# Two-layer multi-mixer transformer block with a capacity-limited mixture of experts

A Trainium2 kernel in Tile, and a series of changes to it. Each change is traced through the code, then its result is given.

The kernel runs two layers over 512 tokens held feature-major in `X`: normalisation, several mixers, an output projection, then a 16-expert MoE. Weights stream through `issue` and `take` into 8 KiB tiles of the `slab` pool, scratch lives in `wk`, constants in `con`, and every PSUM tile is one of eight banks of `psp`. Routing gives each token a position `posm` in its expert's list; positions below `cap` are gathered by one-hot matmuls and scattered back into `X`. Tokens at or beyond `cap` are counted into `flag`, and a pass under `tc.If(rv > 0)` loops over the experts to add them. Semaphores come from the tracked reads and writes of each tile, and a tile's slot is released after all its accessors.

## The inputs

The reference program's inputs, by name, type and shape:

~~~text
x: float32 [1, 256, 1024]
c: float32 [1, 1024]
ctx: float32 [1, 256, 1024]
c_ctx: float32 [1024]
ada_w: float32 [2, 1024, 6144]
ada_b: float32 [2, 6144]
norm_mix: float32 [2, 1024]
norm_ffn: float32 [2, 1024]
w_in: float32 [2, 1024, 3584]
hgrn_lb_logits: float32 [2, 2, 256]
hgrn_norm: float32 [2, 256]
conv_w: float32 [2, 3, 256]
ret_decay_logit: float32 [2, 2, 4]
ret_norm: float32 [2, 256]
q_norm: float32 [2, 64]
k_norm: float32 [2, 64]
w_out: float32 [2, 1024, 1024]
router_group_w: float32 [2, 1024, 4]
router_group_b: float32 [2, 4]
router_expert_w: float32 [2, 1024, 16]
router_expert_b: float32 [2, 16]
expert_w_gate: float32 [2, 16, 1024, 512]
expert_w_up: float32 [2, 16, 1024, 512]
expert_w_down: float32 [2, 16, 512, 1024]
~~~

## The kernel

This version passes the check below. Parts that the changes do not touch are left out, as marked.

~~~python
from contextlib import ExitStack
import numpy as np
import concourse.bass as bass
import concourse.tile as tile
from concourse import mybir
from concourse.bass import ds
F32 = mybir.dt.float32
F32R = mybir.dt.float32r
BF16 = mybir.dt.bfloat16
I32 = mybir.dt.int32
U8 = mybir.dt.uint8
AF = mybir.ActivationFunctionType
OP = mybir.AluOpType
AX = mybir.AxisListType
D = 1024
NX = 256
NT = 512
DEPTH = 2
KT = D // 128
NE = 16
DE = 512
EPS = 1e-6
BLOCKS = (3, 2)
NSLAB = 19
V_ADAB, V_NMIX, V_NFFN, V_LB, V_HN, V_RN, V_CONV = 0, 48, 56, 64, 72, 74, 76
V_ROUT, V_QN, V_KN, V_DEC, V_RB = 82, 338, 402, 466, 474
V_END = 494
C_ID, C_BONE, C_SEL1, C_COS, C_SIN = 0, 128, 256, 384, 448
C_SEL20, C_PAR, C_REV4, C_SLOT, C_TRI, C_MEAN = 512, 532, 534, 538, 634, 762
C_LEV = 794
C_END = 922
def host_consts():
    p = np.arange(128)
    c = np.zeros((128, C_END), np.float32)
    c[:, C_ID:C_ID + 128] = np.eye(128)
    c[:, C_BONE:C_BONE + 128] = (p[:, None] // 64 == p[None, :] // 64) / 64.0
    c[:, C_SEL1:C_SEL1 + 128] = (p[:, None] % 32 == 0)
    inv = (10000.0 ** (-np.arange(16, dtype=np.float32) / np.float32(16))).astype(np.float32)
    for ch in range(2):
        t = np.arange(128) + ch * 128
        row, col = (t // 64).astype(np.float32), (t % 64).astype(np.float32)
        ang = np.concatenate([row[:, None] * inv, col[:, None] * inv], -1).astype(np.float32)
        c[:, C_COS + 32 * ch:C_COS + 32 * ch + 32] = np.cos(ang)
        c[:, C_SIN + 32 * ch:C_SIN + 32 * ch + 32] = np.sin(ang)
    c[:, C_SEL20:C_SEL20 + 20] = (p[:, None] % 32 == np.arange(20)[None, :])
    c[:64, C_PAR + 1] = 1.0
    c[64:, C_PAR] = 1.0
    c[:, C_REV4:C_REV4 + 4] = [4, 3, 2, 1]
    c[:, C_SLOT:C_SLOT + 96] = np.arange(96)
    c[:, C_TRI:C_TRI + 128] = p[:, None] < p[None, :]
    c[:, C_MEAN:C_MEAN + 32] = 1.0 / D
    x = p[:, None] ^ p[None, :]
    c[:, C_LEV:C_LEV + 128] = np.where(x > 0, np.floor(np.log2(np.maximum(x, 1))), -1)
    return c
def build(tc, xT, cT, vec, cst, ada, w_in, w_out, wg, wu, wd, outT, es, dbg=None, blocks=BLOCKS):
    nc = tc.nc
    dbg = dbg or {}
    V, S, G, T = nc.vector, nc.scalar, nc.gpsimd, nc.tensor
    con = es.enter_context(tc.tile_pool(name="con", bufs=1))
    slab = es.enter_context(tc.tile_pool(name="slab", bufs=NSLAB))
    wk = es.enter_context(tc.tile_pool(name="wk", bufs=2))
    psp = es.enter_context(tc.tile_pool(name="ps", bufs=8, space=bass.MemoryType.PSUM))
    cnt = [0]
    def nm(s):
        cnt[0] += 1
        return f"{s}_{cnt[0]}"
    def sl(shape, dt=F32, name="s"):
        return slab.tile([128] + list(shape), dt, name=nm(name), tag="s")
    def ps(shape=(512,), name="ps"):
        return psp.tile([128] + list(shape), F32, name=nm(name), tag="ps")
    def wt(shape, tag, dt=F32, bufs=None):
        if tag == "t":
            return wk.tile([128, 516], F32, name=nm(tag), tag=tag, bufs=8)[:, :shape[0]]
        return wk.tile([128] + list(shape), dt, name=nm(tag), tag=tag, **({"bufs": bufs} if bufs else {}))
    def tap(name, ap, idx=None):
        if name in dbg:
            nc.scalar.dma_start(dbg[name] if idx is None else dbg[name][idx], ap)
    def mm(out, lhsT, rhs, start, stop, **kw):
        T.matmul(out, lhsT, rhs, start=start, stop=stop, **kw)
    def act(out, in_, f=AF.Copy, **kw):
        S.activation(out, in_, f, **kw)
    def tt(out, a, b, op, eng=V):
        eng.tensor_tensor(out, a, b, op=op)
    cs_raw = con.tile([128, KT, 2], F32, name="cs_raw")
    nc.scalar.dma_start(cs_raw, cT)
    cb = con.tile([128, C_END], F32, name="cb")
    vb = con.tile([128, DEPTH, V_END], F32, name="vb")
    mk = con.tile([128, 7, 128], U8, name="mk")
    nc.scalar.dma_start(vb, vec)
    nc.scalar.dma_start(cb, cst)
    for i in range(7):
        V.tensor_scalar(mk[:, i], cb[:, C_LEV:C_LEV + 128], float(i), None, op0=OP.is_equal)
    ident = cb[:, C_ID:C_ID + 128]
    bone = cb[:, C_BONE:C_BONE + 128]
    sel1 = cb[:, C_SEL1:C_SEL1 + 128]
    mean32 = cb[:, C_MEAN:C_MEAN + 32]
    par = cb[:, C_PAR:C_PAR + 2]
    epst = con.tile([128, 1], F32, name="epst")
    V.memset(epst, EPS)
    tri = con.tile([128, 128], BF16, name="tri")
    ones = con.tile([128, 128], BF16, name="ones")
    G.memset(ones, 1.0)
    onec = con.tile([128, 1], F32, name="onec")
    G.memset(onec, 1.0)
    csil = con.tile([128, KT, 32], F32, name="csil")
    G.memset(csil, 0.0)
    sg0 = con.tile([128, KT, 2], F32, name="sg0")
    act(sg0, cs_raw, AF.Sigmoid)
    tt(csil[:, :, 0:2], cs_raw, sg0, OP.mult)
    V.tensor_copy(tri, cb[:, C_TRI:C_TRI + 128])
    plan = []
    def add(src):
        plan.append(src)
    def add_layer_mix(l):
        for u in range(7):
            for h in range(2):
                add(w_in[l, u][:, 4 * h:4 * h + 4, :])
    def add_ada(l, us):
        for u in us:
            for h in range(2):
                add(ada[l, u][:, 4 * h:4 * h + 4, :])
    def add_out(l):
        for u in range(2):
            for h in range(2):
                add(w_out[l, u][:, 4 * h:4 * h + 4, :])
    def add_exp(l):
        for e in range(NE):
            for src in (wg, wu):
                r = src[l, e].rearrange("(p j) f -> p j f", j=8)
                for h in range(2):
                    add(r[:, 4 * h:4 * h + 4, :])
            r = wd[l, e].rearrange("(p j) d -> p j d", j=4)
            for h in range(2):
                add(r[:, 2 * h:2 * h + 2, :])
# ... lines 135 to 146 left out
    def issue(n):
        while issued[0] < min(n, len(plan)):
            i = issued[0]
            src = plan[i]
            t = sl(src.shape[1:], name="w")
            nc.sync.dma_start(t, src)
            tiles[i] = t
            issued[0] += 1
    def take():
        i = taken[0]
        issue(i + 1)
        issue(i + 1 + depth[0])
        taken[0] += 1
        return tiles.pop(i)
    mods = [con.tile([128, 48, 2], F32, name=f"mods{l}") for l in range(DEPTH)]
    def ada_unit(l, u):
        pm = ps(name="ada")
        for h in range(2):
            w = take()
            for kk in range(4):
                k = 4 * h + kk
                M = 32 if k == 0 else 2
                for c in range(4):
                    T.matmul(pm[32 * c:32 * c + M, 0:128], csil[:, k, 0:M], w[:, kk, c * 128:(c + 1) * 128],
                             start=(k == 0), stop=(k == 7), skip_group_check=True)
        sb = wt([128], "adas")
        act(sb, pm[:, 0:128])
        pt = ps(name="adaT")
        T.transpose(pt[:, 0:128], sb, ident)
        tt(mods[l][:, 4 * u:4 * u + 4, :], pt[:, 0:128].rearrange("p (c r) -> p c r", r=32)[:, :, 0:2],
           vb[:, l, V_ADAB + 4 * u:V_ADAB + 4 * u + 4][:, :, None].to_broadcast([128, 4, 2]), OP.add)
    def gains(l, scale_kind, vofs):
        a = con.tile([128, 8, 2], F32, name=nm("gain"))
        V.scalar_tensor_tensor(a, mods[l][:, 8 * scale_kind:8 * scale_kind + 8, :], 1.0,
                               vb[:, l, vofs:vofs + 8][:, :, None].to_broadcast([128, 8, 2]),
                               op0=OP.add, op1=OP.mult)
        return a
    def rms(X, n):
        pp = ps(name="ss")
        for j in range(8):
            sq = wt([512], "t")
            act(sq[:, :n], X(j)[:, :n], AF.Square)
            g = j % 4
            mm(pp[32 * g:32 * g + 32, :n], mean32, sq[:, :n], j < 4, j >= 4)
        part = wt([512], "t")
        act(part[:, :n], pp[:, :n])
        pb = ps(name="ssb")
        mm(pb[:, :n], sel1, part[:, :n], True, True)
        r = wt([512], "t")
        act(r[:, :n], pb[:, :n], AF.Sqrt, bias=epst)
        V.reciprocal(r[:, :n], r[:, :n])
        return r
    def modulated(X, r, gain, shift, j, n, out):
        xn = wt([512], "t")
        tt(xn[:, :n], X(j)[:, :n], r[:, :n], OP.mult)
        for s in range(n // NX):
            V.tensor_scalar(out[:, s * NX:(s + 1) * NX], xn[:, s * NX:(s + 1) * NX],
                            gain[:, j, s:s + 1], shift[:, j, s:s + 1], op0=OP.mult, op1=OP.add)
    def pair(tiles_):
        return lambda j: tiles_[j // 4][:, j % 4]
    def mixers(l, X):
        full = l == 0
        NQ = NT if full else NX
        NCQ = NQ // 128
# ... lines 211 to 213 left out
        shift = m[:, 0:8, :]
        r = rms(X, NT)
        hh = [sl([4, 512], F32R, "hxh") for _ in range(2)]
        hl = [sl([4, 512], F32R, "hxl") for _ in range(2)]
        for j in range(8):
            h = wt([512], "t")
            modulated(X, r, gain, shift, j, NT, h)
            act(hh[j // 4][:, j % 4], h)
            tt(hl[j // 4][:, j % 4], h, hh[j // 4][:, j % 4].bitcast(F32), OP.subtract)
        hxh, hxl = pair(hh), pair(hl)
        def project(groups):
            for h in range(2):
                w = take()
                for k2 in range(2):
                    whi = wt([2, 512], "whi", F32R, bufs=2)
                    wlo = wt([2, 512], "wlo", F32R, bufs=2)
                    src = w[:, 2 * k2:2 * k2 + 2, :]
                    act(whi, src)
                    tt(wlo, src, whi.bitcast(F32), OP.subtract, G)
                    for kk in range(2):
                        k = 4 * h + 2 * k2 + kk
# ... lines 235 to 251 left out
        def silu_of(dst, p, n):
            s = wt([512], "t")
            act(s[:, :n], p, AF.Sigmoid)
            tt(dst, p, s[:, :n], OP.mult)
# ... lines 256 to 259 left out
        Q = sl([4, NQ], name="Q")
# ... lines 261 to 264 left out
        VS = sl([2048], name="VS")
# ... lines 266 to 269 left out
        pz = [ps(name="pz") for _ in range(4)]
        project([(pz[c], 'f', c, NT) for c in range(4)])
        Fg = sl([4, 512], name="F")
        Kp = sl([4, 512], name="K")
        if not full:
            lb = con.tile([128, 2, 4], F32, name="lb")
            dl = con.tile([128, 4], F32, name="dl")
# ... lines 277 to 287 left out
        TT = sl([2048], name="T")
# ... lines 289 to 292 left out
        B = 2
        while B <= 128:
            n = 4 * (NT // B)
            tb[B] = TT[:, o:o + n].rearrange("p (h n) -> p h n", h=4)
            o += n
            B *= 2
        def a_diag(h, ap_of=None):
            base = Am[h // 2][:, h % 2]
            dims = [[512, NCQ // 2], [384, 2], [1, 128]]
            return bass.AP(tensor=base.tensor, offset=base.offset, ap=[list(base.ap[0])] + dims)
        def a_off(h):
            return Am[h // 2][:, h % 2].rearrange("p a b -> p (a b)")[:, 0:NCQ * 256].rearrange(
                "p (a r) -> p a r", r=512)[:, :, 128:384]
        def upd(dst, Bt, hs, B, fwd_hi, n0, n1):
            nb = (n1 - n0) // (2 * B)
            v = dst[:, hs, n0:n1].rearrange("p h (n two b) -> p h n two b", two=2, b=B)
            t = Bt[:, hs, n0 // B:n1 // B].rearrange("p h (n two) -> p h n two", two=2)
            for rows, hi in ((slice(0, 64), fwd_hi), (slice(64, 128), not fwd_hi)):
                x = v[rows, :, :, 1 if hi else 0, :]
                y = t[rows, :, :, 0 if hi else 1][:, :, :, None].to_broadcast([64, 2, nb, B])
                tt(x, x, y, OP.mult)
        def level(hp, i):
# ... lines 315 to 324 left out
            B = 1 << i
# ... lines 326 to 355 left out
        def head_out(hp, p, gofs, sg, kidx):
            sq = wt([512], "t")
            act(sq[:, :NQ], p, AF.Square)
            pm = ps(name="hn")
            mm(pm[:, :NQ], bone, sq[:, :NQ], True, True)
            rs = wt([512], "t")
            act(rs[:, :NQ], pm[:, :NQ], AF.Sqrt, bias=epst)
            V.reciprocal(rs[:, :NQ], rs[:, :NQ])
            V.scalar_tensor_tensor(rs[:, :NQ], p, vb[:, l, gofs + hp:gofs + hp + 1], rs[:, :NQ],
                                   op0=OP.mult, op1=OP.mult)
            tt(mx(kidx)[:, :NQ], rs[:, :NQ], sg, OP.mult)
# ... lines 367 to 412 left out
        QK = sl([3, 512], name="qkT")
# ... lines 414 to 420 left out
        for h in range(4):
            kv = h // 2
            rows = slice(64 * kv, 64 * kv + 64)
            PA = sl([6, 256], name="PT")
            PT, PC = PA[:, 0:4], PA[:, 4:6]
# ... lines 426 to 454 left out
        RQ = sl([4, 512], name="RQK")
        RK = RQ[:, 2:4]
# ... lines 457 to 463 left out
        RV = sl([2048], name="RV")
# ... lines 465 to 483 left out
        lgt = con.tile([128, 3, 8], F32, name=nm("lg"))
# ... lines 485 to 489 left out
        rel = wt([384], "t")
        G.iota(rel, pattern=[[1, 384]], base=-128, channel_multiplier=-1, allow_small_or_imprecise_dtypes=True)
        dd = sl([5, 384], name="dd")
        V.tensor_scalar(dd[:, 0], rel, 0.0, None, op0=OP.max)
        V.tensor_scalar(dd[:, 1], rel, -1.0, 0.0, op0=OP.mult, op1=OP.max)
        V.tensor_scalar(dd[:, 2], rel, 0.0, None, op0=OP.is_ge)
        V.tensor_scalar(dd[:, 3], rel, 0.0, None, op0=OP.is_le)
        ex = sl([4, 384], name="ex")
# ... lines 498 to 513 left out
        CB = sl([4, 512], name="convb")
        for c in range(2):
            act(CB[:, c, :NQ], pg[2 + c][:, :NQ])
        for hp in range(2):
            p = ps(name="ro")
            PR = {}
            for h in (2 * hp, 2 * hp + 1):
# ... lines 521 to 523 left out
                for sc in range(4):
                    n = NX if sc < 2 else NQ
                    pp = ps(name="rs")
                    mm(pp[:, :n], RK[rows, hp, 128 * sc:128 * sc + 128], RQ[rows, hp, :n], True, True)
                    off = 128 * (1 - sc % 2)
                    if sc < 2:
# ... lines 530 to 539 left out
            if full:
                for sc in (2, 3):
                    for h in (2 * hp, 2 * hp + 1):
                        o = slice(64 * (h % 2), 64 * (h % 2) + 64)
                        mm(p[o, NX:NT], Vr[:, sc, 64 * h:64 * h + 64], PR[h][sc][:, NX:NT], sc == 2, sc == 3)
            head_out(hp, p[:, :NQ], V_RN, sgr[:, hp], 4 + hp)
        pc = [ps(name="pc") for _ in range(4)]
        project([(pc[c][:, :NQ], 'f', c, NQ) for c in range(4)])
        ns = NQ // NX
        for c in range(2):
            cc = wt([512], "t")
            act(cc[:, :NQ], pc[c][:, :NQ])
            u = wt([516], "t").rearrange("p (s t) -> p s t", s=2)
            G.memset(u[:, :, 0:1], 0.0)
            G.memset(u[:, :, 257:258], 0.0)
            tt(u[:, :ns, 1:257], cc[:, :NQ].rearrange("p (s t) -> p s t", s=ns),
               pc[2 + c][:, :NQ].rearrange("p (s t) -> p s t", s=ns), OP.mult)
            y = wt([512], "t")
            yv = y[:, :NQ].rearrange("p (s t) -> p s t", s=ns)
            wv = [vb[:, l, V_CONV + 3 * c + t:V_CONV + 3 * c + t + 1] for t in range(3)]
# ... lines 560 to 567 left out
        for k in (6, 7, 0, 1, 4, 5, 2, 3):
            act(pair(mh)(k)[:, :NQ], mx(k)[:, :NQ])
            tt(pair(ml)(k)[:, :NQ], mx(k)[:, :NQ], pair(mh)(k)[:, :NQ].bitcast(F32), OP.subtract)
        return pair(mh), pair(ml)
    def out_proj(l, mh, ml, X, gate):
        NQ = NT if l == 0 else NX
        for u in range(2):
            pw = [ps(name="pw") for _ in range(4)]
            for h in range(2):
                w = take()
                for k2 in range(2):
                    whi = wt([2, 512], "whi", F32R, bufs=2)
                    wlo = wt([2, 512], "wlo", F32R, bufs=2)
                    src = w[:, 2 * k2:2 * k2 + 2, :]
                    act(whi, src)
                    tt(wlo, src, whi.bitcast(F32), OP.subtract, G)
                    for kk in range(2):
                        k = 4 * h + 2 * k2 + kk
# ... lines 586 to 590 left out
            for c in range(4):
                j = 4 * u + c
                for s in range(NQ // NX):
                    V.scalar_tensor_tensor(X(j)[:, NX * s:NX * s + NX], pw[c][:, NX * s:NX * s + NX],
                                           gate[:, j, s:s + 1], X(j)[:, NX * s:NX * s + NX],
                                           op0=OP.mult, op1=OP.add)
    def moe(l, X, gate):
        n = NT if l == 0 else NX
        nch = n // 128
        nb = blocks[l]
        cap = 32 * nb
        QS = 4 * cap
        gain = gains(l, 4, V_NFFN)
        shift = mods[l][:, 24:32, :]
        r = rms(X, n)
        H = [sl([4, n], name="H") for _ in range(2)]
# ... lines 607 to 612 left out
        for j in range(8):
            g = j % 4
            mm(pp[32 * g:32 * g + 32, :n], vb[:, l, V_ROUT + 32 * j:V_ROUT + 32 * j + 32], Hp(j), j < 4, j >= 4)
        part = wt([512], "t")
        act(part[:, :n], pp[:, :n])
        pl = ps([16, 32], name="lg")
        for c in range(nch):
            mm(pl[:, c, 0:20], part[:, 128 * c:128 * c + 128], cb[:, C_SEL20:C_SEL20 + 20], True, True)
        rw = sl([20, nch, 16], name="rw")
        lgx = con.tile([128, nch, 20], F32, name=nm("lgx"))
        tt(lgx, pl[:, 0:nch, 0:20], vb[:, l, V_RB:V_RB + 20][:, None, :].to_broadcast([128, nch, 20]), OP.add)
        gl = lgx[:, :, 0:4]
        el = lgx[:, :, 4:20]
        rev = cb[:, C_REV4:C_REV4 + 4][:, None, :].to_broadcast([128, nch, 4])
        def f(i, w=4):
            return rw[:, i, :, 0:w]
        def b4(a):
            return a.to_broadcast([128, nch, 4])
        def first_max(src, mxo, oh, tmp):
            V.tensor_reduce(mxo, src, axis=AX.X, op=OP.max)
            tt(oh, src, b4(mxo), OP.is_equal)
            tt(oh, oh, rev, OP.mult)
            V.tensor_reduce(tmp, oh, axis=AX.X, op=OP.max)
            tt(oh, oh, b4(tmp), OP.is_equal)
        gmax, tmp, ohg = f(0, 1), f(1, 1), f(2)
        first_max(gl, gmax, ohg, tmp)
# ... lines 639 to 641 left out
        gs = f(4, 1)
        V.tensor_reduce(gs, ge, axis=AX.X, op=OP.add)
        gp = f(5, 1)
        V.reciprocal(gp, gs)
        sel = rw[:, 6]
        for c in range(nch):
            tt(sel[:, c].rearrange("p (g e) -> p g e", g=4), el[:, c].rearrange("p (g e) -> p g e", g=4),
               ohg[:, c][:, :, None].to_broadcast([128, 4, 4]), OP.mult)
        ing = f(7)
        V.tensor_reduce(ing, sel.rearrange("p c (g e) -> p c e g", g=4), axis=AX.X, op=OP.add)
        m1, oh1 = f(8, 1), f(9)
        first_max(ing, m1, oh1, tmp)
# ... lines 654 to 669 left out
        tt(oh1, oh1, oh2, OP.add)
        msk_, comb = rw[:, 17], rw[:, 18]
        for c in range(nch):
            og = ohg[:, c][:, :, None].to_broadcast([128, 4, 4])
            tt(msk_[:, c].rearrange("p (g e) -> p g e", g=4), og, both[:, c][:, None, :].to_broadcast([128, 4, 4]), OP.mult)
            tt(comb[:, c].rearrange("p (g e) -> p g e", g=4), og, oh1[:, c][:, None, :].to_broadcast([128, 4, 4]), OP.mult)
        tap(f"comb{l}", comb)
        mb = con.tile([128, nch, 16], BF16, name=nm("mb"))
        V.tensor_copy(mb, msk_)
        pc = ps([32, 16], name="cum")
        for c in range(nch):
            for d in range(c + 1):
                mm(pc[:, c], tri if d == c else ones, mb[:, d], d == 0, d == c)
        posm = rw[:, 19]
        V.scalar_tensor_tensor(posm, pc[:, 0:nch], 1.0, msk_, op0=OP.add, op1=OP.mult)
        V.tensor_scalar(posm, posm, -1.0, None, op0=OP.add)
        ovc = rw[:, 0]
        V.tensor_scalar(rw[:, 1], posm, float(cap), None, op0=OP.is_ge)
        tt(ovc, rw[:, 1], comb, OP.mult)
        novr = wt([1], "novr")
        V.tensor_reduce(novr, rw[:, 1], axis=AX.XY, op=OP.add)
        pf = ps(name="nov")
        mm(pf[0:1, 0:1], novr, onec, True, True)
        flag = con.tile([1, 1], I32, name=nm("flag"))
        V.tensor_copy(flag, pf[0:1, 0:1])
        TH = [sl([2, 1024], F32R, "th") for _ in range(nch // 2)]
        TL = [sl([2, 1024], F32R, "tl") for _ in range(nch // 2)]
        for c in range(nch):
            for hf in range(2):
                p = ps(name="tp")
                for j in range(4):
                    T.transpose(p[:, 128 * j:128 * j + 128], Hp(4 * hf + j)[:, 128 * c:128 * c + 128], ident)
                fs = slice(512 * hf, 512 * hf + 512)
                act(TH[c // 2][:, c % 2, fs], p)
                tt(TL[c // 2][:, c % 2, fs], p, TH[c // 2][:, c % 2, fs].bitcast(F32), OP.subtract)
        iota = cb[:, C_SLOT:C_SLOT + cap][:, None, None, :].to_broadcast([128, nch, 4, cap])
        def gather(q):
            es_ = slice(4 * q, 4 * q + 4)
            Sh = sl([nch, QS], F32R, "S")
            Sw = sl([nch, QS], F32, "Sw")
            s4 = Sh.rearrange("p c (e s) -> p c e s", e=4)
            tt(s4, iota, posm[:, :, es_][:, :, :, None].to_broadcast([128, nch, 4, cap]), OP.is_equal)
            tt(Sw.rearrange("p c (e s) -> p c e s", e=4), s4.bitcast(F32),
               comb[:, :, es_][:, :, :, None].to_broadcast([128, nch, 4, cap]), OP.mult, G)
            Xg = [sl([4, QS], name="Xg") for _ in range(2)]
            for j in range(8):
                p = ps(name="gx")
                i = 0
                for t_ in (TH, TL):
                    for c in range(nch):
                        mm(p[:, :QS], t_[c // 2][:, c % 2].rearrange("p (f e) -> p f e", e=8)[:, :, j], Sh[:, c],
# ... lines 721 to 728 left out
            for r_ in range(nb):
                p = ps(name="pt")
                for c in range(nch):
                    T.transpose(p[:, 128 * c:128 * c + 128], Sw[:, c, 128 * r_:128 * r_ + 128], ident)
                P = Pt[:, r_]
                act(P, p[:, :n], AF.Sign)
                w = wt([1], f"wsl{r_}", bufs=2)
                V.tensor_reduce(w, p[:, :n], axis=AX.X, op=OP.add)
                Pq.append(P)
                ws.append(w)
            return pair(Xg), Pq, ws
        for q in range(4):
            Xq, Pq, ws = gather(q)
            W = {}
            outs = []
            for r_ in range(nb):
# ... lines 745 to 749 left out
                for pt, base in ((pg, 0), (pu, 2)):
                    for j in range(8):
                        for b in range(4):
                            o = 32 * (4 * r_ + b)
                            mm(pt[32 * b:32 * b + 32], Xq(j)[:, o:o + 32], W[eb[b]][base + j // 4][:, j % 4], j == 0, j == 7)
                hs = wt([512], "t")
                act(hs, pg, AF.Silu)
                tt(hs, hs, pu, OP.mult)
                p = ps(name="hT")
                for jj in range(4):
                    T.transpose(p[:, 128 * jj:128 * jj + 128], hs.rearrange("p (f e) -> p f e", e=4)[:, :, jj], ident)
                hT = wt([512], "t").rearrange("p (a b) -> p a b", a=4)
                act(hT, p.rearrange("p (a b) -> p a b", a=4))
                pd = [ps(name="d") for _ in range(2)]
                for nn in range(2):
                    for jj in range(4):
                        for b in range(4):
                            mm(pd[nn][32 * b:32 * b + 32], hT[:, jj, 32 * b:32 * b + 32],
                               W[eb[b]][4 + jj // 2][:, jj % 2, 512 * nn:512 * nn + 512], jj == 0, jj == 3)
                ohl = sl([2, 1024], F32R, "o")
                for nn in range(2):
                    fs = slice(512 * nn, 512 * nn + 512)
                    act(ohl[:, 0, fs], pd[nn], AF.Copy, scale=ws[r_])
                    V.scalar_tensor_tensor(ohl[:, 1, fs], pd[nn], ws[r_], ohl[:, 0, fs].bitcast(F32),
                                           op0=OP.mult, op1=OP.subtract)
                outs.append(ohl)
            for j in range(8):
                p = ps(name="sc")
                i = 0
                for r_ in range(nb):
                    for hl_ in range(2):
                        mm(p[:, :n], outs[r_][:, hl_, 128 * j:128 * j + 128], Pq[r_], i == 0, i == 2 * nb - 1)
                        i += 1
                for s in range(n // NX):
                    xs = X(j)[:, NX * s:NX * s + NX]
                    V.scalar_tensor_tensor(xs, p[:, NX * s:NX * s + NX], gate[:, j, s:s + 1], xs, op0=OP.mult, op1=OP.add)
        rv = nc.values_load(flag[0:1, 0:1], min_val=0, max_val=2 * NT)
        with tc.If(rv > 0):
            hx = sl([2, 1024], name="fh")
            wb = [sl([2048], name="fw") for _ in range(2)]
            hs, hT, wc = wt([512], "t"), wt([512], "t"), wt([1], "novr")
            pa, pb, pd = ps(name="fa"), ps(name="fb"), [ps(name="fd") for _ in range(2)]
            with tc.For_i(0, NE, 1) as e:
                for c in range(nch):
                    tt(hx[:, 0], TH[c // 2][:, c % 2].bitcast(F32), TL[c // 2][:, c % 2].bitcast(F32), OP.add)
                    hv = hx[:, 0].rearrange("p (f e) -> p f e", e=8)
                    for hf in range(2):
                        for j in range(4):
                            T.transpose(pd[hf][:, 128 * j:128 * j + 128], hv[:, :, 4 * hf + j], ident)
                        V.tensor_copy(hx[:, 1, 512 * hf:512 * hf + 512], pd[hf])
                    for w_, p in ((wg, pa), (wu, pb)):
                        src = w_[l, ds(e, 1)].rearrange("a (p j) f -> p (a j) f", j=8)
                        for hf in range(2):
                            w = wb[hf].rearrange("p (j f) -> p j f", j=4)
                            nc.sync.dma_start(w, src[:, 4 * hf:4 * hf + 4, :])
                            for j in range(4):
                                k = 4 * hf + j
                                mm(p, hx[:, 1, 128 * k:128 * k + 128], w[:, j], k == 0, k == 7)
                    act(hs, pa, AF.Silu)
                    tt(hs, hs, pb, OP.mult)
                    for jj in range(4):
                        T.transpose(pa[:, 128 * jj:128 * jj + 128], hs.rearrange("p (f e) -> p f e", e=4)[:, :, jj], ident)
                    V.tensor_copy(hT, pa)
                    src = wd[l, ds(e, 1)].rearrange("a (p j) d -> p (a j) d", j=4)
                    for hf in range(2):
                        w = wb[hf].rearrange("p (j d) -> p j d", j=2)
                        nc.sync.dma_start(w, src[:, 2 * hf:2 * hf + 2, :])
                        for j in range(2):
                            jj = 2 * hf + j
                            for nn in range(2):
                                mm(pd[nn], hT[:, 128 * jj:128 * jj + 128], w[:, j, 512 * nn:512 * nn + 512], jj == 0, jj == 3)
                    V.tensor_copy(wc, ovc[:, c, ds(e, 1)])
                    for nn in range(2):
                        V.tensor_scalar(hx[:, 0, 512 * nn:512 * nn + 512], pd[nn], wc, None, op0=OP.mult)
                    s = c // 2
                    for hf, p in ((0, pa), (1, pb)):
                        for j in range(4):
                            o = 512 * hf + 128 * j
                            T.transpose(p[:, 128 * j:128 * j + 128], hx[:, 0, o:o + 128], ident)
                            xs = X(4 * hf + j)[:, 128 * c:128 * c + 128]
                            V.scalar_tensor_tensor(xs, p[:, 128 * j:128 * j + 128], gate[:, 4 * hf + j, s:s + 1], xs,
                                                   op0=OP.mult, op1=OP.add)
    def load_x():
        t = [sl([4, 512], name="X") for _ in range(2)]
        for i in range(2):
            nc.scalar.dma_start(t[i], xT[:, 4 * i:4 * i + 4, :])
        return pair(t)
    X0 = load_x()
    for u in range(4):
        ada_unit(0, u)
    mh, ml = mixers(0, X0)
    X = load_x()
    for u in (4, 5):
        ada_unit(0, u)
    out_proj(0, mh, ml, X, mods[0][:, 16:24, :])
    for k in range(8):
        tap("x1", X(k), (slice(None), k))
# ... lines 847 to 856 left out
    for j in range(8):
        nc.sync.dma_start(outT[:, j], X(j)[:, :NX])
def host_arrays(i):
    f = lambda a: np.ascontiguousarray(a)
    tok = np.concatenate([i['x'][0], i['ctx'][0]], 0)
    a = {}
    a['xT'] = f(tok.T.reshape(8, 128, NT).transpose(1, 0, 2))
    a['cT'] = f(np.stack([i['c'][0], i['c_ctx']], -1).reshape(8, 128, 2).transpose(1, 0, 2))
    v = np.empty((128, DEPTH, V_END), np.float32)
    fe = lambda x: x.reshape(-1, 128).T
    lbl = i['hgrn_lb_logits'].reshape(DEPTH, 2, 4, 64).transpose(1, 3, 0, 2).reshape(128, DEPTH * 4)
    for l in range(DEPTH):
        v[:, l, V_ADAB:V_ADAB + 48] = fe(i['ada_b'][l])
        v[:, l, V_NMIX:V_NMIX + 8] = fe(i['norm_mix'][l])
        v[:, l, V_NFFN:V_NFFN + 8] = fe(i['norm_ffn'][l])
        v[:, l, V_LB:V_LB + 8] = lbl
        v[:, l, V_HN:V_HN + 2] = fe(i['hgrn_norm'][l])
        v[:, l, V_RN:V_RN + 2] = fe(i['ret_norm'][l])
        v[:, l, V_CONV:V_CONV + 6] = i['conv_w'][l].reshape(3, 2, 128).transpose(2, 1, 0).reshape(128, 6)
        r = np.zeros((128, 8, 32), np.float32)
        r[:, :, 0:4] = i['router_group_w'][l].reshape(8, 128, 4).transpose(1, 0, 2)
        r[:, :, 4:20] = i['router_expert_w'][l].reshape(8, 128, 16).transpose(1, 0, 2)
        v[:, l, V_ROUT:V_ROUT + 256] = r.reshape(128, 256)
        v[:, l, V_QN:V_QN + 64] = i['q_norm'][l][None]
        v[:, l, V_KN:V_KN + 64] = i['k_norm'][l][None]
        v[:, l, V_DEC:V_DEC + 8] = i['ret_decay_logit'][l].reshape(1, 8)
        v[:, l, V_RB:V_RB + 4] = i['router_group_b'][l][None]
        v[:, l, V_RB + 4:V_RB + 20] = i['router_expert_b'][l][None]
    a['vec'] = v
    a['cst'] = host_consts()
    a['ada'] = f(i['ada_w'].reshape(DEPTH, 8, 128, 12, 512).transpose(0, 3, 2, 1, 4))
    w = i['w_in']
    c = lambda s, n=256: w[:, :, s:s + n]
    z = w[:, :, 512:1024].reshape(DEPTH, D, 2, 4, 64).transpose(0, 1, 3, 2, 4).reshape(DEPTH, D, 512)
    aq = w[:, :, 3072:3328].reshape(DEPTH, D, 4, 64)[:, :, [0, 2, 1, 3]].reshape(DEPTH, D, 256)
    cols = [c(0), c(256), z, aq, c(3328), c(2048), c(2304), c(2560), c(1024), c(2816), c(1280), c(1536), c(1792)]
    a['w_in'] = f(np.concatenate(cols, -1).reshape(DEPTH, 8, 128, 7, 512).transpose(0, 3, 2, 1, 4))
    a['w_out'] = f(i['w_out'].reshape(DEPTH, 8, 128, 2, 512).transpose(0, 3, 2, 1, 4))
    a['wg'], a['wu'], a['wd'] = f(i['expert_w_gate']), f(i['expert_w_up']), f(i['expert_w_down'])
    return a
_ORDER = ['xT', 'cT', 'vec', 'cst', 'ada', 'w_in', 'w_out', 'wg', 'wu', 'wd']
def kernel(**inputs):
    import concourse.bacc as _bacc
    import concourse.tile as _tile
    from concourse.bass_utils import run_bass_kernel_spmd as _run
    host = host_arrays({k: np.asarray(v) for k, v in inputs.items()})
    nc = _bacc.Bacc("TRN2", target_bir_lowering=False, num_devices=1)
    arrays, args = {}, []
    for name in _ORDER:
        a = host[name]
        arrays[f"in_{name}_dram"] = a
        args.append(nc.dram_tensor(f"in_{name}_dram", a.shape, mybir.dt.from_np(a.dtype), kind="ExternalInput").ap())
    args.append(nc.dram_tensor("out_0_dram", (128, 8, NX), F32, kind="ExternalOutput").ap())
    with _tile.TileContext(nc) as tc, ExitStack() as es:
        build(tc, *args, es)
    r = _run(nc, [arrays], core_ids=[0])
    got = np.asarray(r.results[0]["out_0_dram"])
    return np.ascontiguousarray(got.transpose(1, 0, 2).reshape(D, NX).T)[None]
~~~

## The check

Each version is built for the chip and then run in the instruction-level simulator with its race detector on. The run must end, and the outputs must be finite and agree with the reference within bounds. A version can fail by a data race (a PSUM bank conflict among them), a semaphore race, a deadlock, NaN or inf, wrong values, a read of memory that it has not written, or a refusal by the build. The simulator fills memory that was never written with NaN and refuses most reads of bytes that still belong to an earlier tile. Tile gives a tile its slot at its first write; tiles of one tag take their slots in the order in which the code first writes them, while other ready work may be reordered; a deadlock over slots is found when the kernel is built.

## Change 1, to the kernel above

~~~diff
--- before.py
+++ after.py
@@ -822,7 +822,8 @@
                     for nn in range(2):
                         V.tensor_scalar(hx[:, 0, 512 * nn:512 * nn + 512], pd[nn], wc, None, op0=OP.mult)
                     s = c // 2
-                    for hf, p in ((0, pa), (1, pb)):
+                    for hf in range(2):
+                        p = ps(name="fo")
                         for j in range(4):
                             o = 512 * hf + 128 * j
                             T.transpose(p[:, 128 * j:128 * j + 128], hx[:, 0, o:o + 128], ident)
~~~

In the overflow pass, the result transposes of each hf now go to a new PSUM tile from ps(name="fo") instead of pa and pb. Two things are to be checked: whether a slot of tag "ps" is free at each first write of p while pa, pb and pd hold theirs, and whether each p stays allocated until the updates of X that read it are done.

`psp` has `bufs=8`, and a 512-column F32 tile fills one 2 KiB bank. `pa`, `pb` and the two `pd` tiles serve every trip of `For_i`, which leaves four slots. The "ps" tiles written before the `If`, such as the `p` named "sc", have their last reader before it, so they drain; tiles written after it stand later in the tag's order. At `nch = 4` the body writes eight "fo" tiles, two per chunk. The fifth waits for the first, and the first is freed by updates that need only its own transposes, `X` and `gate`. No update waits for a later `p`, so every first write gets a slot.

A slot is released after all accessors of its tile. For one `p` these are four `T.transpose` writes, each into its own 128 columns, and four `V.scalar_tensor_tensor` reads of those columns. The tracked read-after-write puts each update behind its transpose, and the bank passes on only after the fourth update of `X`.

Verdict: it passes the check.

Result: the version passed the check.

## Change 2, on top of change 1

~~~diff
--- before.py
+++ after.py
@@ -27,8 +27,7 @@
 V_END = 494
 C_ID, C_BONE, C_SEL1, C_COS, C_SIN = 0, 128, 256, 384, 448
 C_SEL20, C_PAR, C_REV4, C_SLOT, C_TRI, C_MEAN = 512, 532, 534, 538, 634, 762
-C_LEV = 794
-C_END = 922
+C_END = 794
 def host_consts():
     p = np.arange(128)
     c = np.zeros((128, C_END), np.float32)
@@ -49,10 +48,12 @@
     c[:, C_SLOT:C_SLOT + 96] = np.arange(96)
     c[:, C_TRI:C_TRI + 128] = p[:, None] < p[None, :]
     c[:, C_MEAN:C_MEAN + 32] = 1.0 / D
-    x = p[:, None] ^ p[None, :]
-    c[:, C_LEV:C_LEV + 128] = np.where(x > 0, np.floor(np.log2(np.maximum(x, 1))), -1)
-    return c
-def build(tc, xT, cT, vec, cst, ada, w_in, w_out, wg, wu, wd, outT, es, dbg=None, blocks=BLOCKS):
+    m = np.zeros((128, 7, 128), np.uint8)
+    for i in range(7):
+        B = 1 << i
+        m[:, i] = (p[:, None] // (2 * B) == p[None, :] // (2 * B)) & (p[:, None] // B != p[None, :] // B)
+    return c, m
+def build(tc, xT, cT, vec, cst, msk, ada, w_in, w_out, wg, wu, wd, outT, es, dbg=None, blocks=BLOCKS):
     nc = tc.nc
     dbg = dbg or {}
     V, S, G, T = nc.vector, nc.scalar, nc.gpsimd, nc.tensor
@@ -88,8 +89,7 @@
     mk = con.tile([128, 7, 128], U8, name="mk")
     nc.scalar.dma_start(vb, vec)
     nc.scalar.dma_start(cb, cst)
-    for i in range(7):
-        V.tensor_scalar(mk[:, i], cb[:, C_LEV:C_LEV + 128], float(i), None, op0=OP.is_equal)
+    nc.scalar.dma_start(mk, msk)
     ident = cb[:, C_ID:C_ID + 128]
     bone = cb[:, C_BONE:C_BONE + 128]
     sel1 = cb[:, C_SEL1:C_SEL1 + 128]
@@ -783,41 +783,48 @@
                 for s in range(n // NX):
                     xs = X(j)[:, NX * s:NX * s + NX]
                     V.scalar_tensor_tensor(xs, p[:, NX * s:NX * s + NX], gate[:, j, s:s + 1], xs, op0=OP.mult, op1=OP.add)
+        tc.no_sync_barrier()
         rv = nc.values_load(flag[0:1, 0:1], min_val=0, max_val=2 * NT)
         with tc.If(rv > 0):
-            hx = sl([2, 1024], name="fh")
-            wb = [sl([2048], name="fw") for _ in range(2)]
-            hs, hT, wc = wt([512], "t"), wt([512], "t"), wt([1], "novr")
-            pa, pb, pd = ps(name="fa"), ps(name="fb"), [ps(name="fd") for _ in range(2)]
             with tc.For_i(0, NE, 1) as e:
                 for c in range(nch):
+                    hx = sl([2, 1024], name="fh")
                     tt(hx[:, 0], TH[c // 2][:, c % 2].bitcast(F32), TL[c // 2][:, c % 2].bitcast(F32), OP.add)
                     hv = hx[:, 0].rearrange("p (f e) -> p f e", e=8)
                     for hf in range(2):
+                        p = ps(name="ft")
                         for j in range(4):
-                            T.transpose(pd[hf][:, 128 * j:128 * j + 128], hv[:, :, 4 * hf + j], ident)
-                        V.tensor_copy(hx[:, 1, 512 * hf:512 * hf + 512], pd[hf])
-                    for w_, p in ((wg, pa), (wu, pb)):
+                            T.transpose(p[:, 128 * j:128 * j + 128], hv[:, :, 4 * hf + j], ident)
+                        V.tensor_copy(hx[:, 1, 512 * hf:512 * hf + 512], p)
+                    pgu = []
+                    for w_ in (wg, wu):
                         src = w_[l, ds(e, 1)].rearrange("a (p j) f -> p (a j) f", j=8)
+                        p = ps(name="fg")
                         for hf in range(2):
-                            w = wb[hf].rearrange("p (j f) -> p j f", j=4)
+                            w = sl([4, 512], name="fw")
                             nc.sync.dma_start(w, src[:, 4 * hf:4 * hf + 4, :])
                             for j in range(4):
                                 k = 4 * hf + j
                                 mm(p, hx[:, 1, 128 * k:128 * k + 128], w[:, j], k == 0, k == 7)
-                    act(hs, pa, AF.Silu)
-                    tt(hs, hs, pb, OP.mult)
+                        pgu.append(p)
+                    hs = wt([512], "t")
+                    act(hs, pgu[0], AF.Silu)
+                    tt(hs, hs, pgu[1], OP.mult)
+                    p = ps(name="fT")
                     for jj in range(4):
-                        T.transpose(pa[:, 128 * jj:128 * jj + 128], hs.rearrange("p (f e) -> p f e", e=4)[:, :, jj], ident)
-                    V.tensor_copy(hT, pa)
+                        T.transpose(p[:, 128 * jj:128 * jj + 128], hs.rearrange("p (f e) -> p f e", e=4)[:, :, jj], ident)
+                    hT = wt([512], "t")
+                    V.tensor_copy(hT, p)
+                    pd = [ps(name="fd") for _ in range(2)]
                     src = wd[l, ds(e, 1)].rearrange("a (p j) d -> p (a j) d", j=4)
                     for hf in range(2):
-                        w = wb[hf].rearrange("p (j d) -> p j d", j=2)
+                        w = sl([2, 1024], name="fw")
                         nc.sync.dma_start(w, src[:, 2 * hf:2 * hf + 2, :])
                         for j in range(2):
                             jj = 2 * hf + j
                             for nn in range(2):
                                 mm(pd[nn], hT[:, 128 * jj:128 * jj + 128], w[:, j, 512 * nn:512 * nn + 512], jj == 0, jj == 3)
+                    wc = wt([1], "novr")
                     V.tensor_copy(wc, ovc[:, c, ds(e, 1)])
                     for nn in range(2):
                         V.tensor_scalar(hx[:, 0, 512 * nn:512 * nn + 512], pd[nn], wc, None, op0=OP.mult)
@@ -884,7 +891,7 @@
         v[:, l, V_RB:V_RB + 4] = i['router_group_b'][l][None]
         v[:, l, V_RB + 4:V_RB + 20] = i['router_expert_b'][l][None]
     a['vec'] = v
-    a['cst'] = host_consts()
+    a['cst'], a['msk'] = host_consts()
     a['ada'] = f(i['ada_w'].reshape(DEPTH, 8, 128, 12, 512).transpose(0, 3, 2, 1, 4))
     w = i['w_in']
     c = lambda s, n=256: w[:, :, s:s + n]
@@ -895,7 +902,7 @@
     a['w_out'] = f(i['w_out'].reshape(DEPTH, 8, 128, 2, 512).transpose(0, 3, 2, 1, 4))
     a['wg'], a['wu'], a['wd'] = f(i['expert_w_gate']), f(i['expert_w_up']), f(i['expert_w_down'])
     return a
-_ORDER = ['xT', 'cT', 'vec', 'cst', 'ada', 'w_in', 'w_out', 'wg', 'wu', 'wd']
+_ORDER = ['xT', 'cT', 'vec', 'cst', 'msk', 'ada', 'w_in', 'w_out', 'wg', 'wu', 'wd']
 def kernel(**inputs):
     import concourse.bacc as _bacc
     import concourse.tile as _tile
~~~

The masks mk now come from the host, tc.no_sync_barrier() precedes the load of flag, and the overflow pass allocates its tiles inside the For_i body. Two things are to be checked: whether hx and each fw tile find a free slab slot beside TH, TL, X and the prefetched weights, and whether accesses before and inside the If stay ordered across that barrier.

At layer 0 `nch` is 4. Seven slab slots are held by tiles that the `If` body itself accesses: two of `X`, one of `rw` through `ovc`, two of `TH` and two of `TL`. With `NSLAB = 19` at most twelve can be free, and prefetched weights take from those. Each chunk of the body now writes one `hx`, four `fw` for gate and up and two for down, which makes 7 × 4 = 28 slab tiles. The 24 loads read only DRAM and the four adds that first write `hx` read only `TH` and `TL`; with 28 tiles the body can use the whole pool.

The `If` is scheduled as one unit, so its first `hx` waits for the body's slots. The seven slots are released only after the body's accesses, which wait for the block. Later tiles of tag "s", the next layer's `hh` and `hl` among them, queue behind `hx`. `act(whi, src)` needs only a loaded `w`, so two `whi` tiles fill both slots, their products wait for `hh` and `hl`, and a third `whi` waits too.

A slot is released after its tile's accessors, so `tc.no_sync_barrier()` frees none. The build stops before any order across it matters.

Verdict: it deadlocks.

Result: the version deadlocked.

~~~text
DeadlockException: Deadlock detected!
Tile whi_949_6403 (needed by I-6405, InstActivation from kernel.py::82) is waiting for a slot of tag 'whi' of pool 'wk' (bufs=2); all of that tag's slots are held by whi_944_6321, whi_946_6361.
Tile fh_828_5875 (needed by I-5862, BassTileConditionalBlock from kernel.py::788) is waiting for a slot of tag 's' of pool 'slab' (bufs=19); only 10 of that tag's slots are held (by X_353_2230, X_354_2231, rw_509_3414, th_516_3483, th_517_3484, tl_518_3485, tl_519_3486, w_809_5654, w_810_5656, w_811_5658), but this control-flow block can't start until as many are free as its body uses.
If the tiles on a line above must be live at the same time, raise bufs= for their tag or give some of them another tag.
  line 918, in kernel: with _tile.TileContext(nc) as tc, ExitStack() as es:
~~~

## Change 3, to the kernel above

~~~diff
--- before.py
+++ after.py
@@ -27,8 +27,7 @@
 V_END = 494
 C_ID, C_BONE, C_SEL1, C_COS, C_SIN = 0, 128, 256, 384, 448
 C_SEL20, C_PAR, C_REV4, C_SLOT, C_TRI, C_MEAN = 512, 532, 534, 538, 634, 762
-C_LEV = 794
-C_END = 922
+C_END = 794
 def host_consts():
     p = np.arange(128)
     c = np.zeros((128, C_END), np.float32)
@@ -49,10 +48,12 @@
     c[:, C_SLOT:C_SLOT + 96] = np.arange(96)
     c[:, C_TRI:C_TRI + 128] = p[:, None] < p[None, :]
     c[:, C_MEAN:C_MEAN + 32] = 1.0 / D
-    x = p[:, None] ^ p[None, :]
-    c[:, C_LEV:C_LEV + 128] = np.where(x > 0, np.floor(np.log2(np.maximum(x, 1))), -1)
-    return c
-def build(tc, xT, cT, vec, cst, ada, w_in, w_out, wg, wu, wd, outT, es, dbg=None, blocks=BLOCKS):
+    m = np.zeros((128, 7, 128), np.uint8)
+    for i in range(7):
+        B = 1 << i
+        m[:, i] = (p[:, None] // (2 * B) == p[None, :] // (2 * B)) & (p[:, None] // B != p[None, :] // B)
+    return c, m
+def build(tc, xT, cT, vec, cst, msk, ada, w_in, w_out, wg, wu, wd, outT, es, dbg=None, blocks=BLOCKS):
     nc = tc.nc
     dbg = dbg or {}
     V, S, G, T = nc.vector, nc.scalar, nc.gpsimd, nc.tensor
@@ -88,8 +89,7 @@
     mk = con.tile([128, 7, 128], U8, name="mk")
     nc.scalar.dma_start(vb, vec)
     nc.scalar.dma_start(cb, cst)
-    for i in range(7):
-        V.tensor_scalar(mk[:, i], cb[:, C_LEV:C_LEV + 128], float(i), None, op0=OP.is_equal)
+    nc.scalar.dma_start(mk, msk)
     ident = cb[:, C_ID:C_ID + 128]
     bone = cb[:, C_BONE:C_BONE + 128]
     sel1 = cb[:, C_SEL1:C_SEL1 + 128]
@@ -818,6 +818,7 @@
                             jj = 2 * hf + j
                             for nn in range(2):
                                 mm(pd[nn], hT[:, 128 * jj:128 * jj + 128], w[:, j, 512 * nn:512 * nn + 512], jj == 0, jj == 3)
+                    wc = wt([1], "novr")
                     V.tensor_copy(wc, ovc[:, c, ds(e, 1)])
                     for nn in range(2):
                         V.tensor_scalar(hx[:, 0, 512 * nn:512 * nn + 512], pd[nn], wc, None, op0=OP.mult)
@@ -883,7 +884,7 @@
         v[:, l, V_RB:V_RB + 4] = i['router_group_b'][l][None]
         v[:, l, V_RB + 4:V_RB + 20] = i['router_expert_b'][l][None]
     a['vec'] = v
-    a['cst'] = host_consts()
+    a['cst'], a['msk'] = host_consts()
     a['ada'] = f(i['ada_w'].reshape(DEPTH, 8, 128, 12, 512).transpose(0, 3, 2, 1, 4))
     w = i['w_in']
     c = lambda s, n=256: w[:, :, s:s + n]
@@ -894,7 +895,7 @@
     a['w_out'] = f(i['w_out'].reshape(DEPTH, 8, 128, 2, 512).transpose(0, 3, 2, 1, 4))
     a['wg'], a['wu'], a['wd'] = f(i['expert_w_gate']), f(i['expert_w_up']), f(i['expert_w_down'])
     return a
-_ORDER = ['xT', 'cT', 'vec', 'cst', 'ada', 'w_in', 'w_out', 'wg', 'wu', 'wd']
+_ORDER = ['xT', 'cT', 'vec', 'cst', 'msk', 'ada', 'w_in', 'w_out', 'wg', 'wu', 'wd']
 def kernel(**inputs):
     import concourse.bacc as _bacc
     import concourse.tile as _tile
~~~

The masks mk are now built on the host and loaded by DMA from msk, and wc in the overflow pass is allocated anew for each chunk. Two things are to be checked: whether the host's masks equal those the C_LEV comparison gave, and whether each wc gets a slot of tag "novr" inside the loop and keeps it until both scalings of pd have read it.

The table held `floor(log2(p ^ q))`, the highest bit in which row and column differ, and -1 on the diagonal; `is_equal` against 0 to 6 gave 1 or 0. On the host, with `B = 1 << i`, equality of the quotients by `2 * B` says the bits above i agree, and inequality of the quotients by `B` then says bit i differs. Both mark the same pairs and leave the diagonal 0. The uint8 array of (128, 7, 128) fits `mk`, `msk` follows `cst` in `_ORDER` and in `build`, and `C_MEAN` + 32 = 794 = `C_END`.

Tag "novr" has the two slots of `wk`. `novr` is last read by the matmul into `pf`, whose copy makes the `flag` that is loaded ahead of the `If`. The `wc` of the tuple is no longer written and takes no slot. At layer 0 a trip writes four `wc` tiles. Each is read by two `V.tensor_scalar`, which wait for `pd` and for no later `wc`. The third copy therefore waits for the first chunk's scalings, and each tile keeps its slot until both are done.

Verdict: it passes the check.

Result: the version passed the check.

## Change 4, on top of change 3

~~~diff
--- before.py
+++ after.py
@@ -818,12 +818,12 @@
                             jj = 2 * hf + j
                             for nn in range(2):
                                 mm(pd[nn], hT[:, 128 * jj:128 * jj + 128], w[:, j, 512 * nn:512 * nn + 512], jj == 0, jj == 3)
-                    wc = wt([1], "novr")
                     V.tensor_copy(wc, ovc[:, c, ds(e, 1)])
                     for nn in range(2):
                         V.tensor_scalar(hx[:, 0, 512 * nn:512 * nn + 512], pd[nn], wc, None, op0=OP.mult)
                     s = c // 2
-                    for hf, p in ((0, pa), (1, pb)):
+                    for hf in range(2):
+                        p = ps(name="fo")
                         for j in range(4):
                             o = 512 * hf + 128 * j
                             T.transpose(p[:, 128 * j:128 * j + 128], hx[:, 0, o:o + 128], ident)
~~~

The overflow pass goes back to the one wc allocated before the loop, and its result transposes go to a new tile from ps(name="fo") for each hf. Two things are to be checked: whether the single wc holds the current chunk's column of ovc at each scaling of pd, and whether each fo tile finds a free PSUM slot beside pa, pb and pd.

The single `wc` takes one of the two "novr" slots; `novr` itself is last read by the matmul into `pf`, before `flag` is loaded. In chunk `c`, `V.tensor_copy(wc, ovc[:, c, ds(e, 1)])` writes it and two `V.tensor_scalar` read it. The Trainium skill's page "VectorE: DVE Perf Modes" says such a [P, 1] scalar is read stale from the preceding Vector op without a semaphore. The tracked read-after-write supplies that wait, and the write-after-read holds the next chunk's copy behind both scalings. Between trips the back edge is a full barrier, so each scaling sees its own column.

`psp` has eight slots. `pa`, `pb` and two `pd` tiles hold four, and "ps" tiles written before the `If` have all their readers before it. At layer 0 a trip writes eight `fo` tiles into the other four slots. The oldest is freed by four updates that need only its own transposes, `X` and `gate`. The next `fo` waits for those and for nothing after itself, so each finds a bank.

Verdict: it passes the check.

Result: the version passed the check.
